# A change to a kernel

A Trainium2 kernel in Tile. Each change is traced through the code before it is run; then its result is given, and at the end why.

## The inputs

From the reference program:

~~~python
D_MODEL = 1024
BATCH = 1
SEQ = 1024
DEPTH = 1
DEC_BATCH = 8
DEC_SEQ = 4
PAST_LEN = 256
PAGE_SIZE = 128
DA_DK = 64
DA_DV = 2 * DA_DK
DA_HEADS = D_MODEL // DA_DV
DA_QK_W = 2 * DA_HEADS * DA_DK
DA_V_W = DA_HEADS * DA_DV
RET_HEADS = 4
RET_DK = D_MODEL // RET_HEADS
RET_DV = D_MODEL // RET_HEADS
RET_QK_W = RET_HEADS * RET_DK
RET_V_W = RET_HEADS * RET_DV
RET_CHUNK = 128
RET_THETA = 10000.0
IN_WIDTHS = (DA_QK_W, DA_QK_W, DA_V_W, RET_QK_W, RET_QK_W, RET_V_W, RET_V_W, D_MODEL, D_MODEL)
W_IN_COLS = sum(IN_WIDTHS)
Q_BLOCK = 128
D_FF = 2816
HALF_STEP = 0.5
ROPE_THETA = 10000.0
NORM_EPS = 1e-6
SUBLN_EPS = 1e-5
GN_EPS = 1e-5
N_MOD = 9
NEG_INF = -1e30
kernel_name = 'hybrid_diffattn_retention_macaron_step'
~~~

The reference program's inputs, by name, type and shape:

~~~text
x_prompt: float32 [1, 1024, 1024]
x_sample: float32 [8, 4, 1024]
cache_k: float32 [1, 20, 128, 16, 64]
cache_v: float32 [1, 20, 128, 8, 128]
state_ret: float32 [1, 8, 4, 256, 256]
page_table: int32 [8, 2]
c_prompt: float32 [1, 1024]
c_sample: float32 [8, 1024]
ada_w: float32 [1, 1024, 9216]
ada_b: float32 [1, 9216]
norm_ffn1: float32 [1, 1024]
norm_mix: float32 [1, 1024]
norm_ffn2: float32 [1, 1024]
ffn1_w_in: float32 [1, 1024, 5632]
ffn1_w_out: float32 [1, 2816, 1024]
ffn2_w_in: float32 [1, 1024, 5632]
ffn2_w_out: float32 [1, 2816, 1024]
w_in: float32 [1, 1024, 9216]
w_out: float32 [1, 1024, 1024]
lam_q1: float32 [1, 64]
lam_k1: float32 [1, 64]
lam_q2: float32 [1, 64]
lam_k2: float32 [1, 64]
subln_g: float32 [1, 128]
ret_norm_g: float32 [1, 1024]
norm_final: float32 [1024]
~~~

## The kernel

This version passes the check below. Parts that the changes do not touch are left out, as marked.

~~~python
import math
from contextlib import ExitStack
from itertools import chain, islice
import numpy as np
import concourse.bass as bass
import concourse.tile as tile
from concourse import mybir
from concourse.masks import make_identity
F32 = mybir.dt.float32
F32R = mybir.dt.float32r
I32 = mybir.dt.int32
AF = mybir.ActivationFunctionType
ALU = mybir.AluOpType
AX = mybir.AxisListType
PSUM = bass.MemoryType.PSUM
DRAM = bass.MemoryType.DRAM
P = 128
HR, QR = 528, 264
D = 1024
KT = 8
SEQ = 1024
NB, TS = 8, 4
NS = NB * TS
ROWS = SEQ + NS
RB = 352
NRB = 3
AHEAD = 5
SC = RB - NS
DFF = 2816
CHUNKS = [[0, 1], [2, 3, 4, 5], [6, 7, 8, 9], [10, 11, 12, 13], [14, 15, 16, 17], [18, 19, 20, 21]]
CHUNKS2 = [[0, 1], [2, 3, 4, 5], [6, 7, 8, 9], [10, 11, 12, 13], [14, 15, 16, 17], [18, 19], [20, 21]]
PAST = 256
LAM_INIT = 0.8 - 0.6 * math.exp(-0.3 * 0)
RH = 4
C_DK, C_EPS6, C_EPS5, C_N0, C_TRI, C_MASK, C_N = 0, 32, 33, 34, 34, 418, 546
S_MSK, S_SELD, S_CV, S_DKS, S_MC, S_SUM, S_BCM, S_DQ, S_N = 0, 64, 96, 98, 102, 110, 142, 174, 302
def _tables():
    f = np.float32
    pos = np.concatenate([np.arange(SEQ), PAST + np.tile(np.arange(TS), NB)]).astype(f)
# ... lines 40 to 42 left out
    cosd = np.tile(np.cos(ang), (4, 1)).astype(f)
# ... lines 44 to 79 left out
    tt = np.tile(np.arange(TS, dtype=np.float64), NB)
# ... lines 81 to 84 left out
    sm[:64, S_SUM:S_SUM + 32] = np.tile(np.eye(32, dtype=f), (2, 1))
# ... lines 86 to 91 left out
def build(tc, i):
    nc = tc.nc
    V, S, T, G = nc.vector, nc.scalar, nc.tensor, nc.gpsimd
# ... lines 95 to 97 left out
    def pool(stack, name, bufs=1, **kw):
        if kw.get("space") is not DRAM:
            kw["reuse_waits"] = "tile"
        return stack.enter_context(tc.tile_pool(name=name, bufs=bufs, **kw))
    def f(ap):
        return ap.bitcast(F32)
# ... lines 104 to 108 left out
    def psum(mm, aux, big, stay=False):
        if banks[0]:
            banks[0][0].close()
        if not stay:
            if bigs[0]:
                bigs[0][0].close()
            es = ExitStack()
            bigs[0] = (es, pool(es, "psb", space=PSUM), big)
        es = ExitStack()
        banks[0] = (es, pool(es, "ps", space=PSUM), mm, aux)
    psum(3, 3, 1)
    def mm_ps(name):
        return banks[0][1].tile([P, 512], F32, tag="mm", name=name, bufs=banks[0][2])
    def aux_ps(name):
        return banks[0][1].tile([P, 512], F32, tag="aux", name=name, bufs=banks[0][3])
    def big_ps(name):
        return bigs[0][1].tile([P, 1024], F32, tag="big", name=name, bufs=bigs[0][2])
    xd = dr.tile([KT * P, ROWS], F32, name="xd")
    gd = [dr.tile([P, ROWS], F32, name=f"gd{k}") for k in range(DFF // P)]
    od = [dr.tile([P, SEQ], F32, name=f"od{k}") for k in range(KT)]
    rd = [dr.tile([P, SEQ], F32, name=f"rd{k}") for k in range(KT)]
    ud = [dr.tile([P, SEQ], F32, name=f"ud{k}") for k in range(KT)]
    md = [dr.tile([2 * P, SEQ], F32, name=f"md{k}") for k in range(KT // 2)]
    ident = cp.tile([P, P], F32, name="ident")
    make_identity(nc, ident)
    ones = cp.tile([P, P], F32, name="ones")
    V.memset(ones[:], 1.0)
    cm = cp.tile([P, C_N0], F32, name="cm")
# ... lines 137 to 139 left out
    pgt = cp.tile([1, 16], I32, name="pgt")
    ld(out=pgt[:], in_=i["page_table"].rearrange("b n -> (b n)").unsqueeze(0))
    idx = []
    def page_index():
        n = len(idx)
        idx.append(nc.sync.value_load(pgt[0:1, n:n + 1], min_val=0, max_val=i["cache_k"].shape[1] - 1))
    hh = [act.tile([P, ROWS], F32R, name=f"hh{k}") for k in range(KT)]
    hl = [act.tile([P, ROWS], F32R, name=f"hl{k}") for k in range(KT)]
    def acth(out, in_, scale=1.0):
        if isinstance(scale, float):
            S.activation(out, in_, AF.Copy, scale=scale)
        else:
            S.activation(out, in_, AF.Identity, scale=scale)
    def split(h, l, src, scale=1.0, eng=None):
        acth(h, src, scale)
        if eng is G:
            for a in range(0, h.shape[1], 2):
                G.tensor_tensor(out=l[:, a:a + 2, :], in0=src[:, a:a + 2, :], in1=f(h)[:, a:a + 2, :], op=ALU.subtract)
        elif isinstance(scale, float) and scale == 1.0:
            (eng or V).tensor_tensor(out=l, in0=src, in1=f(h), op=ALU.subtract)
        else:
            V.scalar_tensor_tensor(out=l, in0=src, scalar=scale, in1=f(h), op0=ALU.mult, op1=ALU.subtract)
    def rbs(rb):
        return slice(rb * RB, (rb + 1) * RB)
    class W:
        def __init__(self, stack, raw, parts, eng=None, **kw):
            self.name = f"w{W.n}"
            W.n += 1
            self.p = pool(stack, self.name, **kw)
            self.raw, self.parts, self.eng = raw, parts, eng
        def load(self, src, k, c, name):
            raw = self.p.tile([P, k, c], F32, tag="wr", name=name + "r", bufs=self.raw)
            ld(out=raw[:], in_=src.rearrange("(k p) c -> p k c", p=P))
            return raw
        def out(self, k, c, name):
            return (self.p.tile([P, k, c], F32R, tag="wh", name=name + "h", bufs=self.parts),
                    self.p.tile([P, k, c], F32R, tag="wl", name=name + "l", bufs=self.parts))
        def get(self, src, k, c, name):
            raw = self.load(src, k, c, name)
            h, l = self.out(k, c, name)
            split(h[:], l[:], raw[:], eng=self.eng)
            return h, l
        def pair(self, src, name, interleaved):
            raws = [self.load(src[kh * 512:(kh + 1) * 512, :], 4, 256, f"{name}{kh}") for kh in range(2)]
            a = self.out(8, P, name + "a")
            b = self.out(8, P, name + "b")
            for kh, raw in enumerate(raws):
                ks = slice(kh * 4, kh * 4 + 4)
                for j, (h, l) in enumerate((a, b)):
                    v = raw[:, :, j::2] if interleaved else raw[:, :, j * P:(j + 1) * P]
                    split(h[:, ks, :], l[:, ks, :], v, eng=self.eng)
            return a, b
    W.n = 0
    behind = [None]
    def mm3(out, ws, xs, first=True, last=True, **kw):
        n = len(ws)
        for j, ((wh, wl_), (xh, xl)) in enumerate(zip(ws, xs)):
            T.matmul(out, wh, xh, start=first and j == 0, stop=False, **kw)
            T.matmul(out, wh, xl, start=False, stop=False, **kw)
            behind[0] = T.matmul(out, wl_, xh, start=False, stop=last and j == n - 1, **kw).ins
    def unit_g(w, rb, name):
        p_ = mm_ps(name)
        h, l = w
        for a in (0, 4):
            mm3(p_[:, :RB], [(h[:, k, :], l[:, k, :]) for k in range(a, a + 4)],
                [(hh[k][:, rbs(rb)], hl[k][:, rbs(rb)]) for k in range(a, a + 4)], first=a == 0, last=a == 4)
            if a == 0:
                yield
        return p_
    def unit(w, rb, name):
        return run(unit_g(w, rb, name))
    def step(side):
        at = behind[0]
        if at is None:
            return next(side, None)
        with tc.issue_after(at):
            next(side, None)
        behind[0] = at
    def weave(main, side, ratio):
        due = 0.0
        for _ in main:
            due += ratio
            while due >= 1.0:
                due -= 1.0
                step(side)
        for _ in side:
            pass
    def zeros(t):
        m, n = t.shape
        V.tensor_scalar(out=t[:], in0=ones[:m, 0:1].to_broadcast([m, n]), scalar1=0.0, scalar2=None, op0=ALU.mult)
    vT = cp.tile([P, 113], F32, name="vT")
    cs = cp.tile([P, KT, 18], F32R, name="cs")
    csf = cp.tile([P, KT, 9], F32, name="csf")
    with tc.tile_pool(name="init", bufs=1) as ip:
        vec = ip.tile([P, P], F32, name="vec")
# ... lines 235 to 243 left out
        c9 = ip.tile([9, D], F32, name="c9")
# ... lines 245 to 252 left out
    subg = cp.tile([P, 1], F32, name="subg")
    V.tensor_scalar(out=subg[:], in0=vT[:, 112:113], scalar1=(1.0 - LAM_INIT) * 0.5, scalar2=None, op0=ALU.mult)
    retg = cp.tile([P, KT], F32, name="retg")
    V.tensor_scalar(out=retg[:], in0=gret, scalar1=0.25, scalar2=None, op0=ALU.mult)
    nlam = cp.tile([P, 1], F32, name="nlam")
    with tc.tile_pool(name="lam", bufs=1) as lp:
        lv = lp.tile([P, 4, 64], F32, name="lv")
        for j, n in enumerate(("lam_q1", "lam_k1", "lam_q2", "lam_k2")):
            ld(out=lv[:, j, :], in_=i[n][0].partition_broadcast(P))
        pr = lp.tile([P, 2, 64], F32, name="pr")
        for j in range(2):
            V.tensor_tensor(out=pr[:, j, :], in0=lv[:, 2 * j, :], in1=lv[:, 2 * j + 1, :], op=ALU.mult)
        sm_ = lp.tile([P, 2], F32, name="sm_")
        V.tensor_reduce(out=sm_[:], in_=pr[:], op=ALU.add, axis=AX.X)
        le = lp.tile([P, 2], F32, name="le")
# ... lines 268 to 270 left out
    RY = 3
    rsq = pool(root, "rsq")
    def rsqrt_cols(sums, scale, eps, name):
        m, n = sums.shape
        x, h, a, y = (rsq.tile([P, 8], F32, tag=f"r{c}", name=f"r{c}{name}", bufs=2)[:m, :n] for c in "xhay")
# ... lines 276 to 283 left out
        for _ in range(3):
# ... lines 285 to 296 left out
    def rsqrt_s(src, n, scale, eps, name):
        p_ = aux_ps(f"rs{name}")
        for j, a in enumerate(src):
            T.matmul(p_[:, :n], ones[:], a, start=j == 0, stop=j == len(src) - 1)
        r = rsq.tile([P, RB], F32, tag="rr", name=f"rr{name}")
        S.activation(r[:, :n], p_[:, :n], AF.Sqrt, bias=eps, scale=scale)
        V.reciprocal(out=r[:, :n], in_=r[:, :n])
        return r
    def run(g):
        while True:
            try:
                next(g)
            except StopIteration as e:
                return e.value
    mods = {}
    def quarter(o):
        return ident[:].rearrange("p (q x) -> p q x", x=32)[:, :, o:o + 9]
    def ada(w, vectors):
        todo = [(v, u, kq) for v in vectors for u in range(2) for kq in range(4)]
        def load(n):
            (j, _, _, whole), u, kq = todo[n]
            c0 = j * D + u * 512
            return (w.load if whole else w.get)(i["ada_w"][0][kq * 256:(kq + 1) * 256, c0:c0 + 512], 2, 512, f"ada{j}_{u}_{kq}")
        def finish(pa, j, kind, g, whole, u):
            pt, t = pa[:, 512:], mods[j]
            T.matmul(pt[:, :36], ab[:], quarter(0) if whole else pick[:], start=True, stop=True)
            tv = t[:, 4 * u:4 * u + 4, :]
            b = vT[:, j * 8 + 4 * u:j * 8 + 4 * u + 4].unsqueeze(2).to_broadcast([P, 4, 9])
            V.tensor_tensor(out=tv, in0=pt[:, :36].rearrange("p (k v) -> p k v", v=9), in1=b, op=ALU.add)
            if kind == "scale":
                V.scalar_tensor_tensor(out=tv, in0=tv, scalar=1.0,
                                       in1=g[:, 4 * u:4 * u + 4].unsqueeze(2).to_broadcast([P, 4, 9]),
                                       op0=ALU.add, op1=ALU.mult)
            elif kind == "half":
                V.tensor_scalar(out=tv, in0=tv, scalar1=0.5, scalar2=None, op0=ALU.mult)
        nxt, ready = load(0), None
        yield
        for n, ((j, kind, g, whole), u, kq) in enumerate(todo):
# ... lines 335 to 337 left out
            if kq == 0:
                m = 9 if whole else 18
                if u == 0:
                    mods[j] = (xp if j < 5 else cp).tile([P, KT, 9], F32, name=f"mod{j}")
# ... lines 342 to 354 left out
    def bc(m, k):
        return m[:, k, 1:9].unsqueeze(2).to_broadcast([P, NB, TS])
    def sumsq(tp, x, rb, acc):
        for k in range(KT):
            if k < 2:
                S.activation(acc[k], x[k][:, rbs(rb)], AF.Square)
            else:
                sq = tp.tile([P, RB], F32, tag="sq", name=f"sq{rb}_{k}", bufs=2)
                S.activation(sq[:], x[k][:, rbs(rb)], AF.Square)
                (V if k % 2 else G).tensor_tensor(out=acc[k % 2], in0=acc[k % 2], in1=sq[:], op=ALU.add)
    def norm(tp, X, rb, mods, gs, sh, tt=None):
        acc = [tp.tile([P, RB], F32, tag=f"acc{j}", name=f"acc{j}_{rb}") for j in range(2)]
# ... lines 367 to 372 left out
        if n < RB:
            dsh = tp.tile([P, KT, 9], F32, tag="dsh", name=f"dsh{rb}")
            V.tensor_tensor(out=dsh[:], in0=sh[:], in1=sh[:, :, 0:1].to_broadcast([P, KT, 9]), op=ALU.subtract)
            xs = tp.tile([P, KT, NS], F32, tag="nxs", name=f"nxs{rb}")
# ... lines 377 to 379 left out
        for k in range(KT):
            t = (tt or tp).tile([P, RB], F32, tag="t", name=f"nt{rb}_{k}", bufs=4)
# ... lines 382 to 392 left out
    def acth_b(out, in_, bias):
        S.activation(out, in_, AF.Identity, bias=bias)
    def residual(tp, x, k, rb, p_, gt):
        residual_at(tp, x, k, rb * RB, RB, p_, gt)
    def residual_at(tp, x, k, c0, wd, p_, gt):
        n = min(wd, SEQ - c0)
        V.scalar_tensor_tensor(out=x[k][:, c0:c0 + n], in0=p_[:, :n], scalar=gt[:, k, 0:1], in1=x[k][:, c0:c0 + n],
                               op0=ALU.mult, op1=ALU.add)
        if n < wd:
            t = tp.tile([P, NS], F32, tag="rs", name=f"rs{k}", bufs=2)
            xs = x[k][:, SEQ:]
            V.tensor_tensor(out=t[:].rearrange("p (b t) -> p b t", t=TS),
                            in0=p_[:, n:wd].rearrange("p (b t) -> p b t", t=TS), in1=bc(gt, k), op=ALU.mult)
            V.tensor_tensor(out=xs, in0=xs, in1=t[:], op=ALU.add)
    def ffn_plain(w, tp, win, fts, lead, pre, back=iter(()), more=iter(()), quiet=0):
        ws = {}
        for q, rb in [(q, rb) for q0 in range(0, len(fts), lead) for rb in range(NRB)
# ... lines 410 to 418 left out
            s_ = tp.tile([P, RB], F32, tag="t", name=f"silu{ft}_{rb}", bufs=4)
# ... lines 420 to 425 left out
    def half(k, c):
        return tuple(t[k][:, c * HR:(c + 1) * HR] for t in (hh, hl))
    def quarters(stack, **kw):
        p_ = pool(stack, "gx", **kw)
        return [[tuple(p_.tile([P, HR], F32R, name=f"g{n}{c}{k}") for n in "hl") for k in range(4)] for c in range(3)]
    def sums(ta, gx):
        def less(a, b, tag, name):
            t = ta.tile([P, HR], F32, tag=tag, name=name, bufs=2)
            u = ta.tile([P, HR], F32, tag="p5", name=name + "u")
            V.tensor_tensor(out=t[:], in0=f(a[0]), in1=f(b[0]), op=ALU.subtract)
            V.tensor_tensor(out=u[:], in0=f(a[1]), in1=f(b[1]), op=ALU.subtract)
            V.tensor_tensor(out=t[:], in0=t[:], in1=u[:], op=ALU.add)
            return t
# ... lines 439 to 449 left out
    def last_sum(ta, gx):
        for k in range(4):
            b21, t2 = half(4 + k, 0), gx[1][k]
            t = ta.tile([P, HR], F32, tag="u2", name=f"t4_{k}", bufs=2)
            u = ta.tile([P, HR], F32, tag="p5", name=f"t4_{k}u")
            V.tensor_tensor(out=t[:], in0=f(b21[0]), in1=f(t2[0][:]), op=ALU.subtract)
            V.tensor_tensor(out=u[:], in0=f(b21[1]), in1=f(t2[1][:]), op=ALU.subtract)
            V.tensor_tensor(out=t[:], in0=t[:], in1=u[:], op=ALU.add)
            split(*half(k, 1), t[:])
            yield
    def ffn_seven(w, ta, gx, win, fts, once, more=iter(()), per=0):
# ... lines 461 to 463 left out
        X_, Q_, Y_ = range(3)
# ... lines 465 to 467 left out
        def weights(ft):
# ... lines 469 to 471 left out
            def two(src, name):
                t = w.p.tile([P, 8, P], F32R, tag=("wh", "wl")[n_slot[0] % 2], name=f"{name}{ft}", bufs=w.parts)
                n_slot[0] += 1
                split(t[:, 0:4, :], t[:, 4:8, :], src)
                return t[:, 0:4, :], t[:, 4:8, :]
            def s_(in0, in1, op, name):
                t = ta.tile([P, 4, P], F32, tag="s", name=f"{name}{ft}", bufs=3)
                V.tensor_tensor(out=t[:], in0=in0, in1=in1, op=op)
                return t[:]
# ... lines 481 to 492 left out
        for ft in fts:
            p = [[banks[0][1].tile([P, 512], F32, tag=f"s{n}{s}", name=f"{n}{ft}_{s}", bufs=1) for s in range(2)]
                 for n in "xqy"]
            p1, u2 = (ta.tile([P, HR], F32, tag=n, name=f"{n}_{ft}", bufs=2) for n in ("p1", "u2"))
            p5, sa = (ta.tile([P, HR], F32, tag=n, name=f"{n}_{ft}") for n in ("p5", "sa"))
# ... lines 498 to 535 left out
    def ffn_out(w, tp, x, wout, gt, after, chunks, reload, bridge=iter(()), more=iter(())):
        def parts(t, ci, q):
            return t[(4 if ci % 2 == 0 else 0) + q]
        def stage(ci):
            for q, ft in enumerate(chunks[ci]):
                if ci == 0:
                    for c in range(2):
                        r = w.p.tile([P, 8, P], F32, tag="wr", name=f"gr{ft}{c}", bufs=w.raw)[:].rearrange("p k c -> p (k c)")[:, :HR]
                        ld(out=r, in_=gd[ft][:, c * HR:(c + 1) * HR])
                        split(*half(4 + 2 * q + c, 0), r)
                else:
                    r = tp.tile([P, ROWS], F32, tag="gr", name=f"gr{ft}", bufs=2)
                    ld(out=r[:], in_=gd[ft][:, :])
                    split(parts(hh, ci, q)[:], parts(hl, ci, q)[:], r[:])
                yield
        assert len(chunks[0]) == 2
        run(stage(0))
        for ci, fs in enumerate(chunks):
# ... lines 554 to 557 left out
            def one(wt, o, rb):
                p_ = aux_ps(f"po{ci}_{o}_{rb}")
                cc = (o * P) % cw
                ws = [(wt[0][:, q, cc:cc + P], wt[1][:, q, cc:cc + P]) for q in range(nf)]
                if ci == 0:
                    c, s = divmod(rb, 2)
                    mm3(p_[:, :QR], ws, [tuple(t[4 + 2 * q + c][:, s * QR:(s + 1) * QR] for t in (hh, hl)) for q in range(nf)])
                    residual_at(tp, x, o, rb * QR, QR, p_, gt())
                else:
                    mm3(p_[:, :RB], ws, [tuple(parts(t, ci, q)[:, rbs(rb)] for t in (hh, hl)) for q in range(nf)])
                    residual(tp, x, o, rb, p_, gt())
            if ci < len(chunks) - 1:
                for ct in range(nf):
                    step(more)
                    wt = w.get(rows[:, ct * cw:(ct + 1) * cw], nf, cw, f"wo{ci}_{ct}")
                    if ci == 0 and ct == 0:
                        reload()
                    for o in range(ct * cw // P, (ct + 1) * cw // P):
# ... lines 576 to 580 left out
            else:
                wts = [w.get(rows[:, ct * cw:(ct + 1) * cw], nf, cw, f"wo{ci}_{ct}") for ct in range(nf)]
                todo = iter(())
                for rb in range(NRB):
                    for o in range(KT):
                        one(wts[o * P // cw], o, rb)
                        if rb == NRB - 1 and o == BO:
                            step(bridge)
                        if o == 2:
# ... lines 590 to 611 left out
    LEAD = 2
    NG = (3, 5, 7)
    NN = 1
    MB = 2
    MC = (6, 7, 8, 9)
    WE = V
    XL = (1, 10)
    XK = 4
    RN = 26
    RU = 0.72
    RD = 1.5
    PQ = 0
    BO = 4
    BE = V
    lower = ExitStack()
    w = W(lower, 2, 4)
    bridge = []
    with ExitStack() as sc, ExitStack() as sb_:
        xp = pool(sc, "x1", side="right")
        ab = xp.tile([P, P], F32, name="ab")
        V.memset(ab[:], 0.0)
        pick = xp.tile([P, 4, 9], F32, name="pick")
        V.tensor_tensor(out=pick[:], in0=quarter(0), in1=quarter(9), op=ALU.add)
        xs1, tas, gx = ExitStack(), ExitStack(), []
        X = pool(xs1, "xa", side="right").tile([P, KT, ROWS], F32, name="X")
        tn = pool(xs1, "n1", side="right")
        tp = pool(sc, "t1")
        with ExitStack() as s2:
            xq = pool(s2, "xn")
            w0 = W(s2, 4, 2)
            for rt in range(9):
                n = P if rt < 8 else NS
                xn = xq.tile([P, D], F32, tag="xn", name=f"xn{rt}", bufs=3)
# ... lines 645 to 656 left out
            run(todo)
        w2 = W(sc, 1, 1)
        more = ada(w2, [(2, "half", None, False), (4, "scale", gmix, False), (3, "shift", None, False), (5, "gate", None, False),
                        (7, "scale", gff2, False), (6, "shift", None, False), (8, "half", None, False)])
        def keep1(X, rb, eng):
            eng(out=xd[:, rbs(rb)].rearrange("(k p) c -> p k c", p=P), in_=X[:, :, rbs(rb)])
        def entry():
            yield from norm(tn, X, 2, mods, 1, 0, tp)
            for rb in range(NRB):
                keep1(X, rb, st)
            xs1.close()
            gx.extend(quarters(tas, side="right"))
            gx.append(pool(tas, "ta", side="right"))
        def back():
            while not gx:
                yield
            yield from sums(gx[3], gx)
        def rv_pair(r):
            return w.pair(win[:, 5120 + r * 256:5120 + (r + 1) * 256], f"rv{r}", False)
        def to_ret():
            yield
            w.eng = BE
            bridge.append(rv_pair(0))
        win1 = i["ffn1_w_in"][0]
        todo = back()
        ffn_plain(w, tp, win1, [0, 1, 2], LEAD, {(0, 0): norm(tn, X, 1, mods, 1, 0, tp), (PQ, 1): entry()}, todo, more, LEAD)
        for _ in todo:
            pass
        psum(0, 0, 1, True)
        ffn_seven(w, gx[3], gx, win1, list(range(3, DFF // P)), last_sum(gx[3], gx), more, 2)
        tas.close()
        psum(3, 3, 1, True)
        X1 = pool(sb_, "xb", side="right").tile([P, KT, ROWS], F32, name="X1")
        x = [X1[:, k, :] for k in range(KT)]
        def reload():
            for k in range(KT):
                ld(out=x[k], in_=xd[k * P:(k + 1) * P, :])
        def after1(tp, rb):
            yield from norm(tp, X1, rb, mods, 4, 3)
            keep1(X1, rb, st if rb == 2 else ld)
        ffn_out(w, pool(sb_, "t1b", side="right"), x, i["ffn1_w_out"][0], lambda: mods[2], after1, CHUNKS, reload, to_ret(), more)
        for _ in more:
            pass
    late = ExitStack()
    sp = pool(late, "samp", side="right")
    gbs, ors = (sp.tile([P, KT, NS], F32, name=n) for n in ("gbs", "ors"))
    rets, rxs = ExitStack(), ExitStack()
    with ExitStack() as left:
        w.eng = G
        up = pool(left, "retu")
        srp = pool(rets, "rets", side="right")
        rp = pool(rets, "ret", side="right")
        rx = pool(rxs, "retx", side="right")
        cosr = up.tile([P, ROWS], F32, name="cosr")
        sinr = up.tile([P, ROWS], F32, name="sinr")
        ld(out=cosr[:], in_=i["t_rot"][2])
        ld(out=sinr[:], in_=i["t_rot"][3])
        tri = up.tile([P, 384], F32, name="tri")
        ld(out=tri[:], in_=i["t_main"][:, C_TRI:C_TRI + 384])
        rq, rk, rv = (rx.tile([P, 2, ROWS], F32, name=n) for n in ("rq", "rk", "rv"))
        def c2(n, o, w_):
            return cs2[:n, o - S_DKS:o - S_DKS + w_]
        def sample_tiles():
            cs2 = srp.tile([P, S_N - S_DKS], F32, name="cs2")
            ld(out=cs2[:], in_=i["t_samp"][:, S_DKS:])
            QX = [srp.tile([P, 544], F32R, name=f"qx{u}") for u in range(2)]
            P96 = srp.tile([96, 64], F32R, name="P96")
            for q in QX + [P96]:
                zeros(q)
            return cs2, QX, P96
        def rope_pair(ws, r, rb, name):
            pe = yield from unit_g(ws[0], rb, f"{name}e{rb}")
            yield
            po = yield from unit_g(ws[1], rb, f"{name}o{rb}")
            c, s_ = cosr[:, rbs(rb)], sinr[:, rbs(rb)]
            for j, (p0, p1, op) in enumerate(((pe, po, ALU.subtract), (po, pe, ALU.add))):
                t = up.tile([P, RB], F32, tag="rt", name=f"{name}t{rb}{j}", bufs=2)
                o = r[:, j, rbs(rb)]
                V.tensor_tensor(out=t[:], in0=p1[:, :RB], in1=s_, op=ALU.mult)
                V.tensor_tensor(out=o, in0=p0[:, :RB], in1=c, op=ALU.mult)
                V.tensor_tensor(out=o, in0=o, in1=t[:], op=op)
            yield
        def values(ws, r, rb):
            for j, ww in enumerate(ws):
                p_ = yield from unit_g(ww, rb, f"rv{r}{j}{rb}")
                S.activation(rv[:, j, rbs(rb)], p_[:, :RB], AF.Copy)
                yield
# ... lines 744 to 761 left out
        def ret_gates(r):
            va, vb = w.pair(win[:, 6144 + r * 256:6144 + (r + 1) * 256], f"rg{r}", False)
            for j, ww in enumerate((va, vb)):
                k = 2 * r + j
                for rb in range(NRB):
                    n = SC if rb == NRB - 1 else RB
                    p_ = yield from unit_g(ww, rb, f"rg{r}{j}{rb}")
                    t = up.tile([P, RB], F32, tag="rt", name=f"rgt{r}{j}{rb}", bufs=2)
# ... lines 770 to 775 left out
        def ret_stream(r):
            so = rp.tile([P, 2, 256], F32, tag="so", name=f"so{r}")
            prev = None
            for c in range(4):
                cs_ = slice(c * 256, (c + 1) * 256)
                def rt(tag, shape, dt=F32, bufs=1):
                    return rp.tile(shape, dt, tag=tag, name=f"{tag}{r}_{c}", bufs=bufs)
# ... lines 783 to 801 left out
                psc = aux_ps(f"psc{r}{c}")
                for j, (o0, q0) in enumerate(((0, 0), (256, P))):
                    n = 256 - q0
                    js = slice(j * P, (j + 1) * P)
# ... lines 806 to 813 left out
                U = big_ps(f"U{r}{c}")
# ... lines 815 to 846 left out
        def ret_sample(r):
            def t_(name, shape, dt=F32, bufs=1):
                return srp.tile(shape, dt, tag="s" + name, name=f"s{name}{r}", bufs=bufs)
            nat = []
            for src, n in ((rk, "k"), (rv, "v")):
# ... lines 852 to 857 left out
                else:
                    V.tensor_copy(out=dst[:], in_=pt[:NS, :256])
                nat.append(dst)
            kf, vf = nat
            K96, V96 = t_("K96", [96, 256], F32R), t_("V96", [96, 256], F32R)
# ... lines 863 to 890 left out
            for b in range(NB):
                sr = srp.tile([P, 2, 256], F32, tag="sst", name=f"st{r}{b}", bufs=4)
                ld(out=sr[:], in_=i["state_ret"][0, b, r].rearrange("(p i) v -> p i v", i=2))
                sh_ = srp.tile([P, 2, 256], F32R, tag="ssth", name=f"sth{r}{b}", bufs=1)
                sl_ = srp.tile([P, 2, 256], F32R, tag="sstl", name=f"stl{r}{b}", bufs=1)
                split(sh_[:], sl_[:], sr[:], G4[r])
                km = srp.tile([96, 256], F32R, tag="skm", name=f"km{r}{b}", bufs=1)
# ... lines 898 to 905 left out
                X_ = aux_ps(f"srx{r}{b}")
                for q in range(2):
                    for j, s_ in enumerate((sh_, sl_)):
                        T.matmul(X_[:64, :256], QX[q][:, b * 64:(b + 1) * 64], s_[:, q, :],
                                 start=q == 0 and j == 0, stop=b > 0 and q == 1 and j == 1)
                if b == 0:
                    T.matmul(X_[:64, :256], P96[:], V96[:], start=False, stop=True)
# ... lines 913 to 924 left out
        for r in range(RH):
# ... lines 926 to 931 left out
            side = chain(stream, sample)
    rxs.close()
    lower.close()
    KP = 3
    KVO = 3
    DST = 52
    DA_PS = (2, 2, 2)
    RATIO = 5
    def da_sample(q_):
        def t_(name, shape, dt=F32, bufs=1, tag=None):
            return q_.tile(shape, dt, tag=tag or name, name=name, bufs=bufs)
# ... lines 943 to 955 left out
        AS = [(t_(f"ash{u}", [P, 544], F32R), t_(f"asl{u}", [P, 544], F32R)) for u in range(2)]
# ... lines 957 to 962 left out
        O = big_ps("so")
        yield
        def front(g, B, vraw, vn):
# ... lines 966 to 968 left out
            if B == 0:
                for u in range(2):
                    split(KTb[u][0][:, :, 256:], KTb[u][1][:, :, 256:], ks[:, hs, :])
                vn.append((t_(f"vnh{g}", [NS, 256], F32R, tag="vnh"), t_(f"vnl{g}", [NS, 256], F32R, tag="vnl")))
                pt = aux_ps(f"vn{g}")
                for h in range(2):
# ... lines 975 to 983 left out
            for j in range(4):
# ... lines 985 to 989 left out
                for r_, cache in ((kr_, i["cache_k"]), (vr_, i["cache_v"])):
                    for pg in range(2):
                        ld(out=r_[:, pg, :], in_=cache[0][bass.ds(idx[2 * b + pg], 1)].rearrange("o s c d -> s (o c d)")[:, hc])
                vraw.append(vr_)
                pt = aux_ps(f"kpt{nm}")
                for h in range(2):
# ... lines 996 to 1011 left out
            V.tensor_tensor(out=co[:], in0=co[:], in1=cvec[:], op=ALU.mult)
            dm = t_(f"sdm{g}{B}", [P, 32], bufs=2, tag="sdm")
            V.tensor_scalar(out=dm[:], in0=cs2[:, S_SELD:S_SELD + 32], scalar1=co[:], scalar2=None, op0=ALU.mult)
            yield
            pa = aux_ps(f"spa{g}{B}")
            for pg in range(2):
                T.matmul(pa[:, pg * 32:(pg + 1) * 32], pe[:, pg * P:(pg + 1) * P], dm[:], start=True, stop=True)
            T.matmul(pa[:NS, 64:96], pe[:, 256:288], dm[:], start=True, stop=True)
            def slots(t, pg):
                return t[:, :528].rearrange("p (j x) -> p j x", x=132)[:, :, pg * 64 + B * 16:]
# ... lines 1022 to 1030 left out
        def back(g, B, vraw, vn):
            a = AS[B]
            Og = O[:64, g * 256:(g + 1) * 256]
            for j in range(4):
# ... lines 1035 to 1038 left out
                mm3(Og, [(a[0][:, j * P + pg * 64:j * P + pg * 64 + 64], a[1][:, j * P + pg * 64:j * P + pg * 64 + 64]) for pg in range(2)],
                    [(vh[:, pg, :], vl[:, pg, :]) for pg in range(2)], first=B == 0 and j == 0, last=False)
                yield
            if B == 0:
# ... lines 1043 to 1079 left out
        rr = rsqrt_s([sq[:].rearrange("p a b -> p (a b)")], 256, 1.0 / P, eps5, "so")[:, :256]
        V.scalar_tensor_tensor(out=qs[:].rearrange("p a b -> p (a b)"), in0=oas[:].rearrange("p a b -> p (a b)"),
                               scalar=subg[:], in1=rr, op0=ALU.mult, op1=ALU.mult)
    with ExitStack() as left, ExitStack() as right:
        gp = pool(left, "gates")
        w = W(left, 2, 2, G)
        up = pool(left, "dau")
        cosd = up.tile([P, ROWS], F32, name="cosd")
        sind = up.tile([P, ROWS], F32, name="sind")
        ld(out=cosd[:], in_=i["t_rot"][0])
        ld(out=sind[:], in_=i["t_rot"][1])
        mask = up.tile([P, P], F32, name="mask")
        ld(out=mask[:], in_=i["t_main"][:, C_MASK:C_MASK + P])
        rq, rk, rv = (up.tile([P, ROWS], F32, name=n) for n in ("daq", "dak", "dav"))
        def rope_half(r, c0, name):
            ww = w.get(win[:, c0:c0 + P], 8, P, name)
            for rb in range(NRB):
                p_ = yield from unit_g(ww, rb, f"{name}p{rb}")
                xs = up.tile([P, RB], F32, tag="xs", name=f"{name}x{rb}", bufs=2)
# ... lines 1099 to 1101 left out
                t = up.tile([P, RB], F32, tag="xt", name=f"{name}t{rb}", bufs=1)
# ... lines 1103 to 1108 left out
        def qkv(h):
            page_index()
            page_index()
            yield from rope_half(rk, 1024 + h * P, f"k{h}")
            yield from rope_half(rq, h * P, f"q{h}")
            ww = w.get(win[:, 2048 + h * P:2048 + (h + 1) * P], 8, P, f"v{h}")
            for rb in range(NRB):
                p_ = yield from unit_g(ww, rb, f"v{h}p{rb}")
                S.activation(rv[:, rbs(rb)], p_[:, :RB], AF.Copy)
                yield
        ends = {}
        def attention(h):
            hc = slice(h * P, (h + 1) * P)
            st0 = dp.tile([P, SEQ], F32R, tag="st0", name=f"st0_{h}")
            st1 = dp.tile([P, SEQ], F32R, tag="st1", name=f"st1_{h}")
            kk0 = dp.tile([P, SEQ], F32R, tag="kk0", name=f"kk0_{h}")
            kk1 = dp.tile([P, SEQ], F32R, tag="kk1", name=f"kk1_{h}")
            kl0 = dp.tile([P, SEQ], F32R, tag="kl0", name=f"kl0_{h}")
            kl1 = dp.tile([P, SEQ], F32R, tag="kl1", name=f"kl1_{h}")
# ... lines 1128 to 1139 left out
            vh = dp.tile([P, 8, P], F32R, tag="vh", name=f"vh_{h}")
            vl = dp.tile([P, 8, P], F32R, tag="vl", name=f"vl_{h}")
            for hf in range(2):
# ... lines 1143 to 1146 left out
                ko = dp.tile([P, 4, P], F32, tag="kvo", name=f"ko{h}{hf}", bufs=KVO)
# ... lines 1148 to 1153 left out
                vo = dp.tile([P, 4, P], F32, tag="kvo", name=f"vo{h}{hf}", bufs=KVO)
# ... lines 1155 to 1159 left out
            def scores(sb, A):
                for qb in (2 * sb, 2 * sb + 1):
                    wd = (qb + 1) * P
                    qc = slice(qb * P, (qb + 1) * P)
                    rs = dp.tile([P, 2], F32, tag="rs", name=f"rs{h}_{qb}", bufs=3)
                    pr = []
                    for c, (s_, k_, l_) in enumerate(((st0, kk0, kl0), (st1, kk1, kl1))):
# ... lines 1167 to 1172 left out
                        mx = dp.tile([P, 1], F32, tag="mx", name=f"mx{h}_{qb}{c}", bufs=3)
                        V.tensor_reduce(out=mx[:], in_=ss[:, :wd], op=ALU.max, axis=AX.X, negate=True)
                        pt = dp.tile([P, SEQ], F32, tag="P", name=f"P{h}_{qb}{c}", bufs=4)
                        S.activation(pt[:, :wd], ss[:, :wd], AF.Exp, bias=mx[:], accum_out=rs[:, c:c + 1])
                        pr.append(pt)
                        if c == 0:
                            yield
# ... lines 1180 to 1185 left out
                    V.scalar_tensor_tensor(out=pr[0][:, :wd], in0=pr[1][:, :wd], scalar=rs[:, 1:2],
                                           in1=pr[0][:, :wd], op0=ALU.mult, op1=ALU.add)
                    A.append(pr[0])
                    yield
            def values(sb, A):
                po = aux_ps(f"o{h}_{sb}")
                parts_ = []
                for kp in range(sb + 1):
# ... lines 1194 to 1200 left out
                    ah = dp.tile([P, 512], F32R, tag="ah", name=f"ah{h}_{sb}{kp}", bufs=2)
                    al = dp.tile([P, 512], F32R, tag="al", name=f"al{h}_{sb}{kp}", bufs=2)
# ... lines 1203 to 1209 left out
                sq = dp.tile([P, 256], F32, tag="osq", name=f"osq{h}_{sb}")
# ... lines 1211 to 1231 left out
            A = [[] for _ in range(4)]
            l2 = dp.tile([P, 8], F32, tag="l2", name=f"l2_{h}", bufs=2)
            on = dp.tile([P, SEQ], F32, tag="on", name=f"on{h}")
            for sb in range(5):
                two = [scores(sb, A[sb])] if sb < 4 else []
                if sb == 0 and h:
                    two.append(ends[h - 1])
                if sb:
                    two.append(values(sb - 1, A[sb - 1]))
                while two:
                    for g in list(two):
# ... lines 1243 to 1251 left out
        def gates(h):
            M = gp.tile([P, SEQ], F32, tag="M", name=f"M{h}")
            ws = {}
            for g, rb in ([(g, rb) for g in (1, 0) for rb in range(NRB)] if h < 7 else
                          [(g, rb) for rb in range(NRB) for g in (1, 0)]):
                if g not in ws:
                    c0 = (7168, 8192)[g] + h * P
                    ws[g] = w.get(win[:, c0:c0 + P], 8, P, f"g{h}_{g}")
                n = SC if rb == NRB - 1 else RB
                r0 = rb * RB
                rc = slice(r0, r0 + n)
                p_ = yield from unit_g(ws[g], rb, f"gp{h}_{g}{rb}")
                t = gp.tile([P, RB], F32, tag="gt", name=f"gt{h}_{g}{rb}", bufs=2)
                S.activation(t[:], p_[:, :RB], AF.Tanh, scale=0.5)
                ov = gp.tile([P, RB], F32, tag="gv", name=f"gv{h}_{g}{rb}", bufs=2)
                if g == 0:
                    for _ in ends[h]:
                        pass
                (st if h == 7 else ld)(out=ov[:, :n], in_=(od, rd)[g][h][:, rc])
                if g == 0:
                    V.scalar_tensor_tensor(out=ov[:, :n], in0=t[:, :n], scalar=1.0, in1=ov[:, :n], op0=ALU.add, op1=ALU.mult)
                    G.tensor_tensor(out=M[:, rc], in0=M[:, rc], in1=ov[:, :n], op=ALU.add)
                    st(out=md[h // 2][h % 2 * P:(h % 2 + 1) * P, rc], in_=M[:, rc])
                    if n < RB:
                        V.tensor_scalar(out=gas[:, h, :], in0=t[:, n:], scalar1=1.0, scalar2=None, op0=ALU.add)
                else:
                    uv = gp.tile([P, RB], F32, tag="gu", name=f"gu{h}_{g}{rb}", bufs=2)
                    (st if h == 7 else ld)(out=uv[:, :n], in_=ud[h][:, rc])
                    G.tensor_tensor(out=ov[:, :n], in0=ov[:, :n], in1=uv[:, :n], op=ALU.mult)
                    V.scalar_tensor_tensor(out=M[:, rc], in0=t[:, :n], scalar=1.0, in1=ov[:, :n], op0=ALU.add, op1=ALU.mult)
                    if n < RB:
                        V.scalar_tensor_tensor(out=gbs[:, h, :], in0=t[:, n:], scalar=1.0, in1=gbs[:, h, :],
                                               op0=ALU.add, op1=ALU.mult)
                yield
        weave(qkv(0), side, RD)
        rets.close()
        sp = pool(late, "samp2", side="right")
        qs, ks, vs, gas = (sp.tile([P, KT, NS], F32, name=n) for n in ("qs", "ks", "vs", "gas"))
# ... lines 1290 to 1292 left out
        for h in range(8):
# ... lines 1294 to 1297 left out
            if h < 7:
                main.append(qkv(h + 1))
            weave(chain(*main), side, DST / (n + 18 * (h < 7)))
        right.close()
        psum(3, 3, 1)
        def to_wout():
            def merged(n0, n1):
                for n_ in range(n0, n1):
                    rb, k = divmod(n_, KT // 2)
                    n = SC if rb == NRB - 1 else RB
                    rc = slice(rb * RB, rb * RB + n)
                    for j in range(2):
                        split(hh[2 * k + j][:, rc], hl[2 * k + j][:, rc], ms[n_][:, j, :n])
                    if len(ms) < NRB * KT // 2:
                        mload()
            w.eng = WE
            for n, _ in enumerate(gates(7)):
                if n in MC:
                    merged(MC.index(n), MC.index(n) + 1)
                yield
            merged(len(MC), 4)
            left.close()
            w2 = W(xs2, 2, 3)
            xp = pool(xs2, "x2")
            X = xp.tile([P, KT, ROWS], F32, name="Y")
            x.extend(X[:, k, :] for k in range(KT))
            wo.append(X)
            wo.append(w2)
            yield
            def xload(rb, behind=None):
                for k in range(0, KT, XK):
                    if behind is not None:
                        V.tensor_copy(out=X[:, k, rb * RB:rb * RB + 1], in_=behind)
                    st(out=X[:, k:k + XK, rbs(rb)], in_=xd[k * P:(k + XK) * P, rbs(rb)].rearrange("(k p) c -> p k c", p=P))
            xload(0)
            order = [(0, 0)]
            for o in range(1, KT):
                order += [(o, 0), (o - 1, 1)]
            for j, (o, rb) in enumerate(order + [(KT - 1, 1)]):
                if rb == 0:
                    ws[o] = w2.get(w_out[:, o * P:(o + 1) * P], 8, P, f"wo{o}")
                p_ = yield from unit_g(ws[o], rb, f"wop{o}_{rb}")
                residual(None, x, o, rb, p_, mods[5])
                yield
                if j in (0, 8):
                    merged(4 if j == 0 else 8, 8 if j == 0 else 12)
                if j in XL:
                    xload(XL.index(j) + 1, p_[:, :1])
        w_out = i["w_out"][0]
        last, tail, xs2, x, wo, ws = ExitStack(), ExitStack(), ExitStack(), [], [], {}
        sx = ExitStack()
        sd = pool(sx, "sd", side="right")
        ms = []
        def mload():
            rb, k = divmod(len(ms), KT // 2)
            n = SC if rb == NRB - 1 else RB
            m = sd.tile([P, 2, RB], F32, tag="m", name=f"m{k}_{rb}", bufs=MB)
            st(out=m[:, :, :n], in_=md[k][:, rb * RB:rb * RB + n].rearrange("(k p) c -> p k c", p=P))
            ms.append(m)
        for _ in range(MB):
            mload()
        weave(to_wout(), da_sample(sd), RATIO)
        sx.close()
        X, w = wo
        w3 = W(last, 3, 3, side="right")
        tp2 = pool(last, "t2", side="right")
        tp = pool(tail, "wo", side="right")
        V.tensor_tensor(out=ors[:], in0=ors[:], in1=gbs[:], op=ALU.mult)
        V.tensor_tensor(out=gas[:], in0=gas[:], in1=qs[:], op=ALU.mult)
        V.tensor_tensor(out=ors[:], in0=ors[:], in1=gas[:], op=ALU.add)
        for k in range(KT):
            split(hh[k][:, SEQ:], hl[k][:, SEQ:], ors[:, k, :])
        def keep(rb):
            st(out=xd[:, rbs(rb)].rearrange("(k p) c -> p k c", p=P), in_=X[:, :, rbs(rb)])
        for n, o in enumerate((5, 6, 7, 0, 1, 2, 3, 4)):
            if n > 2:
                w.eng = G if n in NG else None
                ws[o] = w.get(w_out[:, o * P:(o + 1) * P], 8, P, f"wo2{o}")
            p_ = unit(ws[o], 2, f"wop{o}_2")
            residual(tp, x, o, 2, p_, mods[5])
            if n in (NN, NN + 2):
                run(norm(tp, X, (n - NN) // 2, mods, 7, 6))
                keep((n - NN) // 2)
        w.eng = None
        xs3, tas, gx = ExitStack(), ExitStack(), []
        def final():
            yield from norm(tp, X, 2, mods, 7, 6)
            keep(2)
            tail.close()
            xs2.close()
            gx.extend(quarters(xs3))
            gx.append(pool(tas, "ta", side="right"))
    with last:
        with ExitStack() as s2:
            fin, accf = [], []
            def after2(tp, rb):
                if not fin:
                    fin.append(pool(s2, "fin", side="right"))
                    gbc = fin[0].tile([P, D], F32, name="gbc")
                    ld(out=gbc[:], in_=i["norm_final"].partition_broadcast(P))
                    accf.extend(fin[0].tile([P, ROWS], F32, name=f"accf{j}") for j in range(2))
                    fin.append(gbc)
                fp, gbc = fin
                sumsq(tp, x, rb, [a[:, rbs(rb)] for a in accf])
# ... lines 1402 to 1404 left out
                pm = mm_ps(f"ym{rb}")
                for j, rc in enumerate(rows):
                    for q, a in enumerate(accf):
                        T.matmul(pm[:, j:j + 1], a[:, rc], ones[:, 0:1], start=q == 0, stop=q == 1)
                cols = rsqrt_cols(pm[:, :len(rts)], 1.0 / D, 1e-6, f"y{rb}")
                for j, (rt_, rc) in enumerate(zip(rts, rows)):
                    yo = fp.tile([P, D], F32, tag="yo", name=f"yo{rt_}", bufs=3)
                    for hf in range(2):
                        pt = (aux_ps if rb == 2 and hf else mm_ps)(f"yt{rt_}_{hf}")
                        for q in range(4):
                            T.transpose(pt[:, q * P:(q + 1) * P], x[hf * 4 + q][:, rc], ident[:])
                        hc = slice(hf * 512, (hf + 1) * 512)
                        if hf and rt_ < 8:
                            S.activation(yo[:, hc], pt[:], AF.Copy, scale=cols[:, j:j + 1])
                            G.tensor_tensor(out=yo[:, hc], in0=yo[:, hc], in1=gbc[:, hc], op=ALU.mult)
# ... lines 1420 to 1426 left out
            def back():
                yield from sums(gx[3], gx)
# ... lines 1429 to 1434 left out
            ffn_seven(w3, gx[3], gx, win2, list(range(2, DFF // P)), last_sum(gx[3], gx))
            tas.close()
            xs3.close()
            psum(3, 3, 1, True)
            X = pool(s2, "x3").tile([P, KT, ROWS], F32, name="Z")
            x = [X[:, k, :] for k in range(KT)]
            def reload2():
                for k in range(KT):
                    ld(out=x[k], in_=xd[k * P:(k + 1) * P, :])
            ffn_out(w3, pool(s2, "t3"), x, i["ffn2_w_out"][0], lambda: mods[8], after2, CHUNKS2, reload2)
    late.close()
    banks[0][0].close()
    bigs[0][0].close()
    root.close()
_INS = ["x_prompt", "x_sample", "cache_k", "cache_v", "state_ret", "page_table", "c_prompt", "c_sample", "ada_w", "ada_b",
        "norm_ffn1", "norm_mix", "norm_ffn2", "ffn1_w_in", "ffn1_w_out", "ffn2_w_in", "ffn2_w_out", "w_in", "w_out",
        "lam_q1", "lam_k1", "lam_q2", "lam_k2", "subln_g", "ret_norm_g", "norm_final"]
_OUTS = [("y_prompt", (1, 1024, 1024)), ("y_sample", (8, 4, 1024)), ("k_prompt", (1, 1, 1024, 16, 64)),
         ("v_prompt", (1, 1, 1024, 8, 128)), ("state_ret_prompt", (1, 1, 4, 256, 256)),
         ("k_sample", (1, 8, 4, 16, 64)), ("v_sample", (1, 8, 4, 8, 128)), ("state_ret_sample", (1, 8, 4, 256, 256))]
def kernel(**inputs):
# ... lines 1456 to 1461 left out
    for n, a in feeds.items():
        arrays[n] = a
        aps[n] = nc.dram_tensor(n, a.shape, mybir.dt.from_np(a.dtype), kind="ExternalInput").ap()
    for n, shape in _OUTS:
        aps[n] = nc.dram_tensor(n, shape, F32, kind="ExternalOutput").ap()
# ... lines 1467 to 1471 left out
~~~

## The check

Each version is built for the chip and then run in the instruction-level simulator with its race detector on. The run must end, and the outputs must be finite and agree with the reference within bounds. A version can fail by a data race, a semaphore race, a deadlock, NaN or inf, wrong values, a read of memory that it has not written, or a refusal by the build. The simulator fills memory that was never written with NaN and refuses most reads of bytes that still belong to an earlier tile. Tile gives a tile its slot at its first write; tiles of one tag take their slots in the order in which the code first writes them, while other ready work may be reordered; a deadlock over slots is found when the kernel is built. The race detector takes semaphore waits and drains, with what follows from them, as order. Queue order serves between TensorE's matmuls and transposes, except in the row-tile case below; on another engine it does not order a compute instruction's write after an earlier compute instruction's read, whatever the distance. It also counts as data races, when nothing orders them, two engines on one PSUM bank and 32-partition quadrant, reads included; two matmuls from different row tiles of one tiling mode into one bank and quadrant; and two Pool instructions in which different Q7 cores both read or both write the same 16 partitions, the cores being counted from each operand's start partition. A wait on an engine's compute instruction covers its earlier compute instructions. Most reads of SBUF or PSUM bytes last written under another tensor's name are refused, padding included.

## Change 1, to the kernel above

~~~diff
--- before.py
+++ after.py
@@ -1012,7 +1012,8 @@
             V.tensor_tensor(out=co[:], in0=co[:], in1=cvec[:], op=ALU.mult)
             dm = t_(f"sdm{g}{B}", [P, 32], bufs=2, tag="sdm")
             V.tensor_scalar(out=dm[:], in0=cs2[:, S_SELD:S_SELD + 32], scalar1=co[:], scalar2=None, op0=ALU.mult)
-            yield
+            for _ in range(3):
+                yield
             pa = aux_ps(f"spa{g}{B}")
             for pg in range(2):
                 T.matmul(pa[:, pg * 32:(pg + 1) * 32], pe[:, pg * P:(pg + 1) * P], dm[:], start=True, stop=True)
@@ -1080,9 +1081,10 @@
         rr = rsqrt_s([sq[:].rearrange("p a b -> p (a b)")], 256, 1.0 / P, eps5, "so")[:, :256]
         V.scalar_tensor_tensor(out=qs[:].rearrange("p a b -> p (a b)"), in0=oas[:].rearrange("p a b -> p (a b)"),
                                scalar=subg[:], in1=rr, op0=ALU.mult, op1=ALU.mult)
+    ring = ExitStack()
+    w = W(ring, 2, 2, G)
     with ExitStack() as left, ExitStack() as right:
         gp = pool(left, "gates")
-        w = W(left, 2, 2, G)
         up = pool(left, "dau")
         cosd = up.tile([P, ROWS], F32, name="cosd")
         sind = up.tile([P, ROWS], F32, name="sind")
@@ -1314,15 +1316,15 @@
             for n, _ in enumerate(gates(7)):
                 if n in MC:
                     merged(MC.index(n), MC.index(n) + 1)
+                if n == 9:
+                    ws[0] = w.get(w_out[:, :P], 8, P, "wo0")
                 yield
             merged(len(MC), 4)
             left.close()
-            w2 = W(xs2, 2, 3)
             xp = pool(xs2, "x2")
             X = xp.tile([P, KT, ROWS], F32, name="Y")
             x.extend(X[:, k, :] for k in range(KT))
             wo.append(X)
-            wo.append(w2)
             yield
             def xload(rb, behind=None):
                 for k in range(0, KT, XK):
@@ -1330,12 +1332,10 @@
                         V.tensor_copy(out=X[:, k, rb * RB:rb * RB + 1], in_=behind)
                     st(out=X[:, k:k + XK, rbs(rb)], in_=xd[k * P:(k + XK) * P, rbs(rb)].rearrange("(k p) c -> p k c", p=P))
             xload(0)
-            order = [(0, 0)]
-            for o in range(1, KT):
-                order += [(o, 0), (o - 1, 1)]
-            for j, (o, rb) in enumerate(order + [(KT - 1, 1)]):
-                if rb == 0:
-                    ws[o] = w2.get(w_out[:, o * P:(o + 1) * P], 8, P, f"wo{o}")
+            order = [(0, 0), (1, 0), (0, 1), (1, 1)] + [(o, rb) for o in range(2, KT) for rb in range(2)]
+            for j, (o, rb) in enumerate(order):
+                if rb == 0 and o:
+                    ws[o] = w.get(w_out[:, o * P:(o + 1) * P], 8, P, f"wo{o}")
                 p_ = yield from unit_g(ws[o], rb, f"wop{o}_{rb}")
                 residual(None, x, o, rb, p_, mods[5])
                 yield
@@ -1358,7 +1358,7 @@
             mload()
         weave(to_wout(), da_sample(sd), RATIO)
         sx.close()
-        X, w = wo
+        X = wo[0]
         w3 = W(last, 3, 3, side="right")
         tp2 = pool(last, "t2", side="right")
         tp = pool(tail, "wo", side="right")
@@ -1385,6 +1385,7 @@
             keep(2)
             tail.close()
             xs2.close()
+            ring.close()
             gx.extend(quarters(xs3))
             gx.append(pool(tas, "ta", side="right"))
     with last:
~~~

### Trace

1. The diff, hunk by hunk.
   - `front` in `da_sample`: one `yield` becomes three, between the write of `dm` and `pa = aux_ps(...)`. No buffer changes.
   - `w = W(left, 2, 2, G)` becomes `w = W(ring, 2, 2, G)`, opened on a new stack before `gates` and `dau`. Tags `wr`, `wh`, `wl` have two slots each.
   - In `to_wout`, `ws[0]` is fetched from `w` at `n == 9` of `gates(7)`. `w2 = W(xs2, 2, 3)` goes, and so does `wo.append(w2)`.
   - `order` is rewritten, and `ws[1]` to `ws[7]` now come from `w`.
   - `X, w = wo` becomes `X = wo[0]`.
   - `final` gains `ring.close()` after `xs2.close()`.

2. Extra yields: can they change data? `dm` is written before them by `V.tensor_scalar`, and `pa` is claimed after them. A yield moves the point at which `weave` resumes the main side. `weave` drains the side with `for _ in side`, so nothing is dropped. The driver that pairs `front` with `back` is left out, so the new interleaving of those two cannot be traced. The dependencies of `dm`, `pe` and `pa` are still on tiles. Nothing printed makes this hunk fail.

3. Pool lifetime. The left side now opens `ring` first, then `gates` and `dau`. `left.close()` removes the latter two, `xs2` opens `x2`, and `final` closes `xs2` and then `ring`. That is last in, first out. Names: `w` inside `to_wout` is the variable of `build`, bound before the generator runs, and `w.eng = WE` sets V, as the default of the removed `w2` did. `wo` holds one item, so `wo[0]` is `X`. The bookkeeping holds.

4. Space. One `[P, 8, P]` fp32 tile is 8*128*4 = 4096 bytes per partition. The ring is 2+2+2 tiles, 24 KiB. The removed `w2` was 2+3+3 tiles, 32 KiB. After `left.close()` the footprint is therefore 8 KiB smaller, and before it the same ring existed on `left`. Growth is nil.

5. The early fetch at `n == 9`. Is a slot free? For h = 7 the order in `gates` is g = 1, 0 for rb = 0, then rb = 1, then rb = 2. Each unit yields once inside `unit_g` (after a == 0) and once at its end, so unit u takes n = 2u and 2u+1. Unit 4 is (g=1, rb=2) with n = 8 and 9. At n = 9 all matmuls on the g=1 weights have been written in the code. The two slots hold g=1 and g=0, and `ws[0]` takes the g=1 slot after its last reader. Unit 5 (g=0, rb=2) still reads the other slot. `ws[1]` is fetched after the loop and takes that one. The local `ws` of `gates` is not the outer `ws`, so index 0 does not clash. The fetch itself is sound.

6. The loop over `order`, first trips: (0,0), (1,0), (0,1), (1,1). Slot A holds `ws[0]` and slot B `ws[1]`. Then (2,0) fetches `ws[2]`, which waits for A: the readers of `ws[0]` are (0,0) and (0,1), both earlier in the code. Does `ws[0]` have a later reader? In the closing loop, `for n, o in enumerate((5, 6, 7, 0, 1, 2, 3, 4))`, o = 0 comes at n = 3, and `if n > 2:` refetches it. So it has none. A middle trip, (4,0): `ws[4]` waits for `ws[2]`, read at (2,0) and (2,1) only. This also passes.

7. Last trips. `ws[5]` goes into B after `ws[3]`, `ws[6]` into A after `ws[4]`, and `ws[7]` into B after `ws[5]`. Does `ws[5]` have a later reader? At n = 0 of the closing loop o = 5 and `n > 2` is false, so no refetch occurs, and `p_ = unit(ws[5], 2, "wop5_2")` reads the tile fetched in the loop. The same holds for o = 6 at n = 1 and o = 7 at n = 2. Three weight pairs must therefore be alive together. The removed `W(xs2, 2, 3)` had three slots for `wh` and `wl`; `W(ring, 2, 2, G)` has two.

8. What the builder then sees. Slot B is released only after every accessor of `ws[5]`, including the matmuls of `wop5_2`. The first write of `wo7h` is `acth(h, src, scale)` in `split`, and it needs that release. Could the scheduler hoist `wop5_2` ahead of `ws[7]`? Its inputs `hh` and `hl` for block 2 come from `merged` and from the `split` of `ors`, which show no need of `ws[7]`. Its output is the test.

9. `unit_g` takes `p_ = mm_ps(name)`, tag `mm`, three slots after `psum(3, 3, 1)`. In the code `wop7_0` and `wop7_1` are first written before `wop5_2`, and tiles of one tag are first written in code order. So the first matmul of `wop5_2` must follow the first matmul of `wop7_0`. That matmul reads `wo7h`, so it must follow the split into slot B. The split waits for the release of `ws[5]`, which waits for `wop5_2`. The cycle is: `wo7h` write, `wop7_0`, `wop5_2`, release of `ws[5]`, `wo7h` write. Free PSUM slots do not help, because the order within the tag binds, not the count.

10. Could the stale slot instead be silently overwritten, giving wrong values? No: the release depends on all accessors, so the write waits rather than overwrites. `ws[6]` has the same trouble one step on: at n = 3 the fetch of `ws[0]` needs a slot, but by then n = 0 has read `ws[5]`, so only the `ws[7]` fetch closes a cycle.

11. Weighing. Steps 2 to 6 show no fault in the yields, the stacks, the space or the early fetch. Step 9 gives a cycle that rests on printed lines and holds on every schedule: three live weight pairs over two slots. A slot cycle is found at build, before any simulated race or value. The forecast is a deadlock over the `wh`/`wl` slots when `ws[7]` is fetched.

Verdict before the run: it deadlocks (chance of passing: 4 in 100).

### Result

The version deadlocked.

~~~text
DeadlockException: Deadlock detected!
Tile wo7h_24550 (needed by I-24552, InstActivation from kernel.py::150) is waiting for a slot of tag 'wh' of pool 'w3' (bufs=2); all of that tag's slots are held by wo5h_24382, wo6h_24492.
Tile wo21r_24890 (needed by I-24891, InstDMACopy from kernel.py::172) is waiting for a slot of tag 'wr' of pool 'w3' (bufs=2); all of that tag's slots are held by wo20r_24787, wo7r_24548.
Tile acc1_1_24826 (needed by I-24828, InstActivation from kernel.py::360) is waiting for a slot of tag 'acc1' of pool 'wo' (bufs=1); all of that tag's slots are held by acc1_0_24694.
Tile wb1h_25347 (needed by I-25349, InstActivation from kernel.py::150) is waiting for a slot of tag 'wh' of pool 'w4' (bufs=3); all of that tag's slots are held by wa0h_25038, wa1h_25341, wb0h_25044.
Tile wb3r_25713 (needed by I-25714, InstDMACopy from kernel.py::172) is waiting for a slot of tag 'wr' of pool 'w4' (bufs=3); all of that tag's slots are held by wa2r_25583, wb1r_25345, wb2r_25581.
If the tiles on a line above must be live at the same time, raise bufs= for their tag or give some of them another tag.
  line 1468, in kernel: with tile.TileContext(nc) as tc:
~~~

## Trying a fix

Step 9 found it: wo7h waits for a wh slot of pool w3 (bufs=2), held by wo5h and wo6h. The repair must leave only two pairs read after the loop. Starting with 6 and 7 and refetching 5 adds no SBUF to the ring, which a third slot would.

~~~diff
--- before.py
+++ after.py
@@ -1370,6 +1370,6 @@
         def keep(rb):
             st(out=xd[:, rbs(rb)].rearrange("(k p) c -> p k c", p=P), in_=X[:, :, rbs(rb)])
-        for n, o in enumerate((5, 6, 7, 0, 1, 2, 3, 4)):
-            if n > 2:
+        for n, o in enumerate((6, 7, 5, 0, 1, 2, 3, 4)):
+            if n > 1:
                 w.eng = G if n in NG else None
                 ws[o] = w.get(w_out[:, o * P:(o + 1) * P], 8, P, f"wo2{o}")
~~~

The ws[5] pair is released after wop5_1, so wo7h can be written before wop6_2. At n = 2 the new wo25 pair takes the slots of ws[6], last read at n = 0, and ws[0] then takes those of ws[7]. Space is unchanged, and each output column still gets one update. The remaining risk is a fault in left-out lines, or in the ring's longer lifetime, that the deadlock hid; it looks small. Chance of passing: 87 in 100.

The patched version passed the check.

The run confirms that ending the reuse of `ws[5]` cures the deadlock; the patched version was not run on a chip. It gives up that reuse, with one more load and split of column 5 at n = 2, and keeps the rest of the change. The cause's "must leave only two pairs read after the loop" is too strong: a third slot would also break this cycle, if space allows, though no run tested it.

## Why change 1 failed

Tiles of one tag are first written in code order, and each write waits until a slot has been released by all accessors of its former tile. The check's text states the order, and the trace applies both parts. Before the change, `W(xs2, 2, 3)` held the three pairs that outlive the loop, so the first trips of the closing loop could read them without a refetch and no later fetch needed their slots before that.

On a chip. The build stops while the instructions are being ordered, so no program exists and nothing reaches a chip.

The trace in hindsight. The forecast was right. Step 7 decided it by its count; step 9 gave the reason no reordering escapes.

Step 10 is false where it says "`ws[6]` has the same trouble one step on": the last reader of `ws[6]` is at n = 1, written before the `ws[0]` fetch at n = 3. Its reason, "n = 0 has read `ws[5]`", concerns the other slot; its conclusion that only the `ws[7]` fetch closes a cycle stands.

The result settles step 8's question: `wop5_2` was not hoisted. The `mm` link of step 9 fits, but the message does not name it. Step 2 could not trace the left-out driver of `front` and `back`; the patched version keeps those yields and passes.

To carry over. When weights move to a ring with fewer slots, count the tiles that a later loop still reads without refetching, and check whether the next fetch needs one of their slots before that read can run.
